# A change to a kernel

A Trainium2 kernel in Tile for eight cores. Each change is traced through the code before it is run; then its result is given, and at the end why.

## The inputs

From the reference program:

~~~python
D_MODEL = 1024
BATCH = 1
SEQ = 4096
DEPTH = 1
CHUNK = 64
Q_BLOCK = 128
FOX_HEADS = 8
FOX_HEAD_DIM = 64
FOX_WIDTH = FOX_HEADS * FOX_HEAD_DIM
RET_HEADS = 4
RET_HEAD_DIM = 128
RET_WIDTH = RET_HEADS * RET_HEAD_DIM
D_MIX = FOX_WIDTH + RET_WIDTH
SPLIT_SIZES = [FOX_WIDTH, FOX_WIDTH, FOX_WIDTH, FOX_WIDTH, FOX_HEADS, RET_WIDTH, RET_WIDTH, RET_WIDTH, RET_WIDTH]
D_IN = sum(SPLIT_SIZES)
ROPE_BASE = 10000.0
NORM_EPS = 1e-6
GN_EPS = 1e-5
kernel_name = "hybrid_fox_retention_block"
_drawn_inputs = setup_float32
def setup_float32(seed: int = 0) -> dict:
    key = jax.random.key(0)
    kx, kg1, kin, kfb, kout, kg2 = jax.random.split(key, 6)
    x = jax.random.normal(kx, (BATCH, SEQ, D_MODEL), jnp.float32)
    pre_norm_gain = 1.0 + 0.02 * jax.random.normal(kg1, (DEPTH, D_MODEL), jnp.float32)
    w_in = jax.random.normal(kin, (DEPTH, D_MODEL, D_IN), jnp.float32) * (D_MODEL ** -0.5)
    fox_forget_bias = jnp.linspace(1.0, 6.0, FOX_HEADS, dtype=jnp.float32)[None, :] + 0.01 * jax.random.normal(kfb, (DEPTH, FOX_HEADS), jnp.float32)
    w_out = jax.random.normal(kout, (DEPTH, D_MIX, D_MODEL), jnp.float32) * (D_MIX ** -0.5)
    post_norm_gain = 1.0 + 0.02 * jax.random.normal(kg2, (DEPTH, D_MODEL), jnp.float32)
    return {"x": x, "pre_norm_gain": pre_norm_gain, "w_in": w_in, "fox_forget_bias": fox_forget_bias, "w_out": w_out, "post_norm_gain": post_norm_gain}
def setup_float32(seed=0):
    import zlib
    import numpy as np
    out = dict(_drawn_inputs(seed))
    spreads = {}
    factors = {}
    for name, (base, spread) in spreads.items():
        noise = np.random.default_rng([zlib.crc32(name.encode()), seed]).standard_normal(out[name].shape)
        drawn = base * np.exp(spread * noise) if base else spread * noise
        out[name] = __import__('jax').numpy.asarray(drawn.astype(out[name].dtype))
    for name, factor in factors.items():
        out[name] = (out[name] * factor).astype(out[name].dtype)
    return out
def setup_inputs():
    return {k: jnp.asarray(v).astype(jnp.bfloat16) for k, v in setup_float32(0).items()}
~~~

## The kernel

This version passes the check below. Lines that stand in the diff are not repeated here, as marked.

~~~python
import numpy as np
import ml_dtypes
# ... lines 3 to 8 stand in the diff
)
BF = mybir.dt.bfloat16
F32 = mybir.dt.float32
ACT = mybir.ActivationFunctionType
ALU = mybir.AluOpType
AX = mybir.AxisListType
GROUPS = [list(range(8))]
NP_BF = ml_dtypes.bfloat16
AXES = ("core_a", "core_b", "hbm")
VW = 68
def input_shard_spec():
    return {"x": (None, AXES, None)}
def _tables():
    lg = np.log1p(-np.exp(np.linspace(np.log(1.0 / 32), np.log(1.0 / 512), 4)))
    inv = 1.0 / (10000.0 ** (np.arange(64) / 64.0))
    ang = np.arange(4096)[:, None] * inv[None, :]
    cos, sin = np.cos(ang), np.sin(ang)
    rope = np.stack([cos, -sin, sin], 1).reshape(8, 4, 128, 3, 64).transpose(0, 2, 1, 3, 4)
    rope = np.ascontiguousarray(rope.reshape(8, 128, 768)).astype(NP_BF)
    i = np.arange(128)
    sc = 128.0 ** -0.5
    dec = np.zeros((128, 4, 4, 128))
    for h in range(4):
        for d in range(4):
            m = np.exp(lg[h] * np.abs(128 * d + i[None, :] - i[:, None]))
            if d == 0:
                m = m * ((i[:, None] // 64) <= (i[None, :] // 64))
            dec[:, h, d, :] = m * sc
    dec = dec.reshape(128, 2048).astype(NP_BF)
    loc = np.arange(512)
    qdec = np.exp(lg[:, None] * (loc[None, :] + 1.0))
    qdec = np.broadcast_to(qdec.reshape(1, 2048), (128, 2048)).astype(NP_BF)
    kdec = np.exp(lg[None, None, :] * (511.0 - (np.arange(4)[None, :, None] * 128 + i[:, None, None]))) * sc
    kdec = kdec.reshape(128, 16).astype(np.float32)
    wst = np.zeros((8, 8, 4))
    for r in range(8):
        for s in range(r):
            wst[r, s] = np.exp(lg * 512.0 * (r - 1 - s))
    wst = np.broadcast_to(wst.reshape(8, 1, 32), (8, 128, 32)).astype(np.float32)
    tri = (i[:, None] <= i[None, :]).astype(NP_BF)
    ident = np.eye(128).astype(NP_BF)
    neg = np.where(i[:, None] > i[None, :], -1e30, 0.0).astype(NP_BF)
    ones = np.ones((128, 128)).astype(NP_BF)
    blk = np.zeros((128, 2))
    blk[:64, 0] = 1
    blk[64:, 1] = 1
    cst = np.concatenate([tri, ident, neg, ones, blk.astype(NP_BF)], axis=1)
    return rope, dec, np.ascontiguousarray(qdec), kdec, np.ascontiguousarray(wst), cst
def kernel(tc, ins, outs):
    nc = tc.nc
    out = outs[0]
    rope_np, dec_np, qdec_np, kdec_np, wst_np, cst_np = _tables()
    rope_d = nc.inline_tensor(rope_np, name="ropetab")
    dec_d = nc.inline_tensor(dec_np, name="dectab")
    qdec_d = nc.inline_tensor(qdec_np, name="qdectab")
    kdec_d = nc.inline_tensor(kdec_np, name="kdectab")
    wst_d = nc.inline_tensor(wst_np, name="wsttab")
    cst_d = nc.inline_tensor(cst_np, name="csttab")
    x = ins["x"][0]
    w_in = ins["w_in"][0].rearrange("(k p) c -> p k c", p=128)
    w_out = ins["w_out"][0].rearrange("(k p) c -> p k c", p=128)
    pid = nc.sync.partition_id()
    from contextlib import ExitStack
    with ExitStack() as es:
        cp = es.enter_context(tc.sbuf_pool(name="const", bufs=1))
        wk = es.enter_context(tc.sbuf_pool(name="work", bufs=2))
        pp = es.enter_context(tc.sbuf_pool(name="pt", bufs=3))
        ps_s = es.enter_context(tc.psum_pool(name="ps_s", bufs=2))
        ps_a = es.enter_context(tc.psum_pool(name="ps_a", bufs=1))
        ps_g = es.enter_context(tc.psum_pool(name="ps_g", bufs=2))
# ... lines 79 to 90 stand in the diff
            eng.dma_start(out=t[:], in_=w_in[:, :, c0:c0 + n])
            return t
        wfv = wload("wfv", 1024, 512, nc.sync)
        wff = wload("wff", 2048, 8, nc.gpsimd)
        fbb = T("fbb", [128, 8])
        nc.gpsimd.dma_start(out=fbb[:], in_=ins["fox_forget_bias"][0:1, :].broadcast_to([128, 8]))
        wfk = wload("wfk", 512, 512, nc.sync)
        wfq = wload("wfq", 0, 512, nc.sync)
        wrk = wload("wrk", 2568, 512, nc.sync)
        rope = T("rope", [128, 4, 3, 64])
        nc.sync.dma_start(out=rope[:], in_=rope_d[bass.ds(pid, 1)].rearrange("o p (t c d) -> p (o t) c d", t=4, c=3))
        kdec = T("kdec", [128, 4, 4], F32)
        nc.sync.dma_start(out=kdec[:], in_=kdec_d[:, :].rearrange("p (t h) -> p t h", t=4))
        wst = T("wst", [128, 8, 4], F32)
        nc.sync.dma_start(out=wst[:], in_=wst_d[bass.ds(pid, 1)].rearrange("o p (r h) -> p (o r) h", r=8))
        wrv = wload("wrv", 3080, 512, nc.sync)
        wrq = wload("wrq", 2056, 512, nc.sync)
        dec = T("dec", [128, 4, 512])
        nc.sync.dma_start(out=dec[:], in_=dec_d[:, :].rearrange("p (h c) -> p h c", h=4))
        qdec = T("qdec", [128, 4, 512])
        nc.sync.dma_start(out=qdec[:], in_=qdec_d[:, :].rearrange("p (h c) -> p h c", h=4))
        wfz = wload("wfz", 1536, 512, nc.sync)
        wrz = wload("wrz", 3592, 512, nc.sync)
        wo = T("wo", [128, 8, 1024])
        nc.sync.dma_start(out=wo[:], in_=w_out)
        g2b = T("g2b", [128, 1024])
        nc.sync.dma_start(out=g2b[:], in_=ins["post_norm_gain"][0:1, :].broadcast_to([128, 1024]))
        mhalf = T("mhalf", [128, 16], F32)
# ... lines 119 to 163 stand in the diff
        flf = fl[:].rearrange("p t h -> p (t h)")
        nc.scalar.activation(fa[:], flf, ACT.Abs)
        fe = T("fe", [128, 32], F32)
        nc.scalar.activation(fe[:], fa[:], ACT.Exp, scale=-1.0)
        fln = T("fln", [128, 32], F32)
        nc.scalar.activation(fln[:], fe[:], ACT.Ln, bias=1.0)
        logf = T("logf", [128, 4, 8], F32)
        nc.vector.scalar_tensor_tensor(out=logf[:].rearrange("p t h -> p (t h)"), in0=flf, scalar=0.0, in1=fln[:], op0=ALU.min, op1=ALU.subtract)
        lf_th = logf[:].rearrange("p t h -> p h t")
        nc.vector.tensor_copy(out=v_send[:, :, :, 65], in_=lf_th)
# ... lines 174 to 195 stand in the diff
            for c in range(2):
                nc.vector.tensor_tensor(out=a[:, :, c, :], in0=p4[:, :, c, :], in1=rope[:, t, 0:1, :].broadcast_to([128, 4, 64]), op=ALU.mult)
                nc.vector.tensor_tensor(out=bb[:, :, c, :], in0=p4[:, :, 1 - c, :], in1=rope[:, t, 1 + c:2 + c, :].broadcast_to([128, 4, 64]), op=ALU.mult)
            rot = wk.tile([128, 512], BF, name="rot")
            nc.vector.tensor_tensor(out=rot[:], in0=a[:].rearrange("p h c d -> p (h c d)"), in1=bb[:].rearrange("p h c d -> p (h c d)"), op=ALU.add)
# ... lines 201 to 293 stand in the diff
                nc.vector.reciprocal(rec[:], accs[hf][:, :, 64])
                nc.vector.tensor_tensor(out=o_send[:, 4 * hf:4 * hf + 4, :], in0=accs[hf][:, :, 0:64], in1=rec[:].unsqueeze(2).broadcast_to([128, 4, 64]), op=ALU.mult)
            o_recv = T(f"o_recv{b}", [128, 8, 64])
            tile_mesh_alltoall_device(tc, o_recv[:], o_send[:], replica_groups=GROUPS)
            o_recvs[b] = o_recv
        szr = T("szr", [128, 4, 512], tag="kdz")
        szf = T("szf", [128, 4, 512], tag="vsz")
        mixT = T("mixT", [128, 8, 512], tag="w", bufs=4)
        scd = T("scd", [128, 4, 1280], tag="p12")
        soff = (0, 512, 896, 1152)
# ... lines 304 to 413 stand in the diff
~~~

## The check

Each version is built for the chip and then run in the instruction-level simulator with its race detector on. The run must end, and the outputs must be finite and agree with the reference within bounds. A version can fail by a data race, a semaphore race, a deadlock, NaN or inf, wrong values, a read of memory that it has not written, or a refusal by the build. The simulator fills memory that was never written with NaN and refuses most reads of bytes that still belong to an earlier tile. Tile gives a tile its slot at its first write; tiles of one tag take their slots in the order in which the code first writes them, while other ready work may be reordered; a deadlock over slots is found when the kernel is built.

## Change 1, to the kernel above

~~~diff
--- before.py
+++ after.py
@@ -3,6 +3,11 @@
 import concourse.bass as bass
 import concourse.tile as tile
 from concourse import mybir
+from concourse.libnrt import (
+    PhysicalAddress,
+    get_dma_mask_from_physical,
+    logical_to_physical_core_id,
+)
 from concourse.kernels.custom_comms.mesh import (
     tile_mesh_allgather_device,
     tile_mesh_alltoall_device,
@@ -79,12 +84,13 @@
         def T(name, shape, dt=BF, tag="", bufs=None):
             return cp.tile(shape, dt, name=name, tag=tag or name, bufs=bufs)
         xin = T("xin", [128, 4, 1024])
+        cst = T("cst", [128, 514])
+        g1b = T("g1b", [128, 1024])
+        nc.scalar.dma_start(out=cst[:, 0:256], in_=cst_d[:, 0:256])
         for t in range(4):
-            (nc.sync if t % 2 == 0 else nc.scalar).dma_start(out=xin[:, t, :], in_=x[t * 128:(t + 1) * 128, :])
-        g1b = T("g1b", [128, 1024])
-        nc.sync.dma_start(out=g1b[:], in_=ins["pre_norm_gain"][0:1, :].broadcast_to([128, 1024]))
-        cst = T("cst", [128, 514])
-        nc.scalar.dma_start(out=cst[:], in_=cst_d[:, :])
+            nc.sync.dma_start(out=xin[:, t, :], in_=x[t * 128:(t + 1) * 128, :])
+        nc.scalar.dma_start(out=g1b[:], in_=ins["pre_norm_gain"][0:1, :].broadcast_to([128, 1024]))
+        nc.scalar.dma_start(out=cst[:, 256:514], in_=cst_d[:, 256:514])
         tri, ident, neg, ones = cst[:, 0:128], cst[:, 128:256], cst[:, 256:384], cst[:, 384:512]
         def wload(name, c0, n, eng):
             t = T(name, [128, 8, n], tag="w" if n == 512 else "", bufs=4 if n == 512 else None)
@@ -119,45 +125,82 @@
         nc.vector.memset(mhalf[:], -0.5)
         def rsqrt(o, i, n):
             nc.gpsimd.tensor_tensor(out=o, in0=i, in1=mhalf[:, 0:n], op=ALU.pow)
+        I32 = mybir.dt.int32
+        def rsqrt_dve(o, i, n):
+            yi = wk.tile([128, 4], I32, name="rsq_i")[:, 0:n]
+            ya = wk.tile([128, 4], F32, name="rsq_a")[:, 0:n]
+            yb = wk.tile([128, 4], F32, name="rsq_b")[:, 0:n]
+            nc.vector.tensor_scalar(yi, i.bitcast(I32), 1, None, op0=ALU.logical_shift_right)
+            nc.vector.tensor_scalar(yi, yi, -1, 0x5F3759DF, op0=ALU.mult, op1=ALU.add)
+            y = yi.bitcast(F32)
+            for it in range(3):
+                nc.vector.tensor_tensor(out=ya, in0=y, in1=y, op=ALU.mult)
+                nc.vector.scalar_tensor_tensor(out=yb, in0=ya, scalar=-0.5, in1=i, op0=ALU.mult, op1=ALU.mult)
+                dst = o if it == 2 else y
+                nc.vector.scalar_tensor_tensor(out=dst, in0=yb, scalar=1.5, in1=y, op0=ALU.add, op1=ALU.mult)
+        ENG = mybir.EngineType
+        es.enter_context(tc.manual_schedule(engines={ENG.PE, ENG.Activation, ENG.DVE, ENG.Pool}))
         xT = T("xT", [128, 8, 512])
-        for t in range(4):
-            ssq = wk.tile([128, 1], F32, name="ssq")
+        KT = T("KT", [66, 8, 512])
+        QT = T("QT", [66, 8, 512])
+        v_send = T("v_send", [128, 8, 4, VW], tag="vsz")
+        nc.gpsimd.memset(v_send[:, :, :, 64:VW], 1.0)
+        nc.gpsimd.memset(KT[64:66, :, :], 1.0)
+        one32 = T("one32", [128, 32], F32)
+        nc.vector.memset(one32[:], 1.0)
+        pf = ps_a.tile([128, 4, 8], F32, name="acc0")
+        nc.vector.memset(pf[:], 0.0)
+        warm = T("warm", [128, 1], F32)
+        nc.scalar.activation(warm[:], one32[:, 0:1], ACT.Square)
+        def proj_mm(p, w, t, ks=range(8)):
+            for k in ks:
+                nc.tensor.matmul(p[:], lhsT=xT[:, k, t * 128:(t + 1) * 128], rhs=w[:, k, :], start=(k == 0), stop=(k == 7))
+        def proj_nat(w, t):
+            p = ps_g.tile([128, 512], F32, name="g")
+            proj_mm(p, w, t)
+            return p
+        def norm_stat(t):
+            ssq = wk.tile([128, 1], F32, name="ssq", bufs=4)
             if t % 2 == 0:
                 sq = wk.tile([128, 1024], BF, name="sq", bufs=1)
                 nc.scalar.activation(sq[:], xin[:, t, :], ACT.Square, accum_out=ssq[:])
             else:
                 sqv = wk.tile([128, 1024], BF, name="y")
                 nc.vector.scalar_tensor_tensor(out=sqv[:], in0=xin[:, t, :], scalar=1.0, in1=xin[:, t, :], op0=ALU.mult, op1=ALU.mult, accum_out=ssq[:])
+            return ssq
+        def norm_scale(t, ssq):
             ms = wk.tile([128, 1], F32, name="ms")
             nc.vector.tensor_scalar(ms[:], ssq[:], 1.0 / 1024, 1e-6, op0=ALU.mult, op1=ALU.add)
             rstd = wk.tile([128, 1], F32, name="rstd")
             rsqrt(rstd[:], ms[:], 1)
             xs = wk.tile([128, 1024], BF, name="xs")
             nc.vector.scalar_tensor_tensor(out=xs[:], in0=xin[:, t, :], scalar=rstd[:], in1=g1b[:], op0=ALU.mult, op1=ALU.mult)
+            return xs
+        def norm_tr(t, xs):
             pt = ps_g.tile([128, 8, 128], BF, name="g")
             for k in range(8):
                 nc.tensor.transpose(pt[:, k, :], xs[:, k * 128:(k + 1) * 128], ident)
-            if t < 3:
-                nc.scalar.copy(out=xT[:, :, t * 128:(t + 1) * 128], in_=pt[:])
-            else:
-                nc.vector.tensor_copy(out=xT[:, :, t * 128:(t + 1) * 128], in_=pt[:])
-        QT = T("QT", [66, 8, 512])
-        KT = T("KT", [66, 8, 512])
-        nc.gpsimd.memset(KT[64:66, :, :], 1.0)
-        def proj_nat(w, t):
-            p = ps_g.tile([128, 512], F32, name="g")
-            for k in range(8):
-                nc.tensor.matmul(p[:], lhsT=xT[:, k, t * 128:(t + 1) * 128], rhs=w[:, k, :], start=(k == 0), stop=(k == 7))
-            return p
-        v_send = T("v_send", [128, 8, 4, VW], tag="vsz")
-        nc.gpsimd.memset(v_send[:, :, :, 64:68], 1.0)
-        pf = ps_a.tile([128, 4, 8], F32, name="acc0")
-        nc.vector.memset(pf[:], 0.0)
-        for t in range(4):
+            nc.scalar.copy(out=xT[:, :, t * 128:(t + 1) * 128], in_=pt[:])
+        def v_tile(t):
             for k in range(8):
                 nc.tensor.matmul(pf[:, t, :], lhsT=xT[:, k, t * 128:(t + 1) * 128], rhs=wff[:, k, :], start=False, stop=(k == 7), skip_group_check=True)
             p = proj_nat(wfv, t)
             nc.vector.tensor_copy(out=v_send[:, :, t, 0:64], in_=p[:].rearrange("p (h d) -> p h d", h=8))
+        sq0 = norm_stat(0)
+        sq2 = norm_stat(2)
+        xs0 = norm_scale(0, sq0)
+        norm_tr(0, xs0)
+        sq1 = norm_stat(1)
+        xs1 = norm_scale(1, sq1)
+        norm_tr(1, xs1)
+        xs2 = norm_scale(2, sq2)
+        norm_tr(2, xs2)
+        sq3 = norm_stat(3)
+        v_tile(0)
+        xs3 = norm_scale(3, sq3)
+        norm_tr(3, xs3)
+        for t in range(1, 4):
+            v_tile(t)
         fl = T("fl", [128, 4, 8], F32)
         nc.vector.tensor_tensor(out=fl[:], in0=pf[:], in1=fbb[:].unsqueeze(1).broadcast_to([128, 4, 8]), op=ALU.add)
         fa = T("fa", [128, 32], F32)
@@ -174,22 +217,21 @@
         nc.vector.tensor_tensor(out=v_send[:, :, :, 66], in0=lf_th, in1=v_send[:, :, :, 65], op=ALU.subtract)
         Vr = T("Vr", [128, 32, VW])
         tile_mesh_alltoall_device(tc, Vr[:].rearrange("p (r t) c -> p r (t c)", r=8), v_send[:].rearrange("p r t c -> p r (t c)"), replica_groups=GROUPS)
-        qk_send = T("qk_send", [64, 2, 8, 512], tag="big")
         for which, w in ((1, wfk), (0, wfq)):
+            qk_send = T(f"qk_send{which}", [64, 8, 512], tag="big", bufs=2)
             for m in range(4):
                 p = ps_g.tile([128, 512], F32, name="g")
                 for k in range(8):
                     nc.tensor.matmul(p[:], lhsT=w[:, k, m * 128:(m + 1) * 128], rhs=xT[:, k, :], start=(k == 0), stop=(k == 7))
                 sc = 1.0 if which else 0.125
-                nc.scalar.activation(qk_send[:, which, 2 * m, :], p[0:64, :], ACT.Copy, scale=sc)
-                nc.vector.tensor_scalar(qk_send[:, which, 2 * m + 1, :], p[64:128, :], sc, None, op0=ALU.mult)
-            tile_mesh_alltoall_device(tc, (KT if which else QT)[0:64], qk_send[:, which], replica_groups=GROUPS)
+                nc.scalar.activation(qk_send[:, 2 * m, :], p[0:64, :], ACT.Copy, scale=sc)
+                nc.vector.tensor_scalar(qk_send[:, 2 * m + 1, :], p[64:128, :], sc, None, op0=ALU.mult)
+            tile_mesh_alltoall_device(tc, (KT if which else QT)[0:64], qk_send[:], replica_groups=GROUPS)
         qT = T("qT", [128, 4, 512])
         kT = T("kT", [128, 4, 512])
         kd = T("kd", [128, 4, 512], tag="kdz")
         rv = T("rv", [128, 4, 512])
-        def ret_qk(which, w, t):
-            p = proj_nat(w, t)
+        def rope_mul(which, t, p):
             p4 = p[:].rearrange("p (h c d) -> p h c d", h=4, c=2)
             a = wk.tile([128, 4, 2, 64], BF, name="rota")
             bb = wk.tile([128, 4, 2, 64], BF, name="rotb")
@@ -201,93 +243,152 @@
             if which:
                 nc.vector.tensor_tensor(out=kd[:, t, :].rearrange("p (h d) -> p h d", h=4), in0=rot[:].rearrange("p (h d) -> p h d", h=4), in1=kdec[:, t, :].unsqueeze(2).broadcast_to([128, 4, 128]), op=ALU.mult)
             return rot
-        def ret_tr(which, t, rot):
+        def ret_tr(which, t, rot, eng):
             pt = ps_g.tile([128, 4, 128], BF, name="g")
             for h in range(4):
                 nc.tensor.transpose(pt[:, h, :], rot[:, h * 128:(h + 1) * 128], ident)
-            nc.vector.tensor_copy(out=(kT if which else qT)[:, :, t * 128:(t + 1) * 128], in_=pt[:])
+            dst = (kT if which else qT)[:, :, t * 128:(t + 1) * 128]
+            if eng == "act":
+                nc.scalar.copy(out=dst, in_=pt[:])
+            else:
+                nc.vector.tensor_copy(out=dst, in_=pt[:])
+        pn = ps_a.tile([128, 3, 32], F32, name="acc0")
+        hl = T("hl", [128, 2, 32])
+        rows = T("rows", [64, 128])
+        negc = T("negc", [128, 32], F32)
+        cg = T("cg", [128, 32], F32)
+        def c_mm():
+            pc = ps_g.tile([128, 2, 32], F32, name="g")
+            nc.vector.memset(pc[:], 0.0)
+            for a, m in ((0, tri), (1, ones)):
+                for c in (65, 66):
+                    nc.tensor.matmul(pc[:, a, :], lhsT=m, rhs=Vr[:, :, c], start=False, stop=(c == 66), skip_group_check=True)
+            cc = T("cc", [128, 2, 32], F32)
+            nc.vector.tensor_copy(out=cc[:], in_=pc[:])
+            incl = T("incl", [128, 32], F32)
+            nc.vector.tensor_tensor_scan(out=incl[:], data0=one32[:], data1=cc[:, 1, :], initial=0.0, op0=ALU.mult, op1=ALU.add)
+            nc.vector.tensor_tensor(out=cg[:], in0=incl[:], in1=cc[:, 1, :], op=ALU.subtract)
+            nc.vector.tensor_tensor(out=cg[:], in0=cg[:], in1=cc[:, 0, :], op=ALU.add)
+            nc.vector.tensor_scalar(negc[:], cg[:], -1.0, None, op0=ALU.mult)
+        def qk_prod(r):
+            prod = wk.tile([64, 2, 512], BF, name="xs")
+            nc.vector.tensor_tensor(out=prod[:], in0=QT[0:64, r:r + 2, :], in1=KT[0:64, r:r + 2, :], op=ALU.mult)
+            return prod
+        def qk_norm_mm(col, r, prod):
+            for i in range(8):
+                nc.tensor.matmul(pn[:, col, 4 * r + i:4 * r + i + 1], lhsT=prod[:, i // 4, (i % 4) * 128:(i % 4 + 1) * 128], rhs=ones[0:64, 0:1], start=False, stop=True, skip_group_check=True)
+        def r_rows():
+            rr = T("rr", [128, 32], F32)
+            nc.vector.tensor_tensor(out=rr[:], in0=cg[:], in1=pn[:, 0, :], op=ALU.subtract)
+            nc.vector.tensor_copy(out=hl[:, 0, :], in_=rr[:])
+            nc.vector.tensor_tensor(out=hl[:, 1, :], in0=rr[:], in1=hl[:, 0, :], op=ALU.subtract)
+        def r_put():
+            pr = ps_g.tile([64, 128], BF, name="g")
+            nc.tensor.transpose(pr[:], hl[:].rearrange("p a j -> p (a j)"), ident)
+            nc.vector.tensor_copy(out=rows[:], in_=pr[:])
+            for a in range(2):
+                nc.sync.dma_start(
+                    out=QT[64 + a:65 + a].rearrange("o r (t i) -> o (r t) i", t=4),
+                    in_=rows[32 * a:32 * a + 32, :])
         e_all = T("e_all", [128, 8, 512], tag="w", bufs=4)
+        prev = None
         for t in range(4):
-            rot = ret_qk(1, wrk, t)
+            rot = rope_mul(1, t, proj_nat(wrk, t))
+            if prev is not None:
+                ret_tr(1, t - 1, prev, "dve")
+            prev = rot
             p = proj_nat(wrv, t)
             nc.scalar.copy(out=rv[:, t, :], in_=p[:])
-            ret_tr(1, t, rot)
         pe = ps_a.tile([128, 4, 128], F32, name="acc1")
         nc.vector.memset(pe[:], 0.0)
-        for t in range(4):
-            for h in range(4):
-                nc.tensor.matmul(pe[:, h, :], lhsT=kd[:, t, h * 128:(h + 1) * 128], rhs=rv[:, t, h * 128:(h + 1) * 128], start=False, stop=(t == 3), skip_group_check=True)
-        e_send = T("e_send", [128, 512])
-        nc.vector.tensor_copy(out=e_send[:], in_=pe[:].rearrange("p h d -> p (h d)"))
-        tile_mesh_allgather_device(tc, e_all[:], e_send[:], "R p f -> S p R f", replica_groups=GROUPS)
-        pc = ps_g.tile([128, 2, 32], F32, name="g")
-        nc.vector.memset(pc[:], 0.0)
-        for a, m in ((0, tri), (1, ones)):
-            for c in (65, 66):
-                nc.tensor.matmul(pc[:, a, :], lhsT=m, rhs=Vr[:, :, c], start=False, stop=(c == 66), skip_group_check=True)
-        cc = T("cc", [128, 2, 32], F32)
-        nc.vector.tensor_copy(out=cc[:], in_=pc[:])
-        one32 = T("one32", [128, 32], F32)
-        nc.vector.memset(one32[:], 1.0)
-        incl = T("incl", [128, 32], F32)
-        nc.vector.tensor_tensor_scan(out=incl[:], data0=one32[:], data1=cc[:, 1, :], initial=0.0, op0=ALU.mult, op1=ALU.add)
-        cg = T("cg", [128, 32], F32)
-        nc.vector.tensor_tensor(out=cg[:], in0=incl[:], in1=cc[:, 1, :], op=ALU.subtract)
-        nc.vector.tensor_tensor(out=cg[:], in0=cg[:], in1=cc[:, 0, :], op=ALU.add)
-        negc = T("negc", [128, 32], F32)
-        nc.vector.tensor_scalar(negc[:], cg[:], -1.0, None, op0=ALU.mult)
-        pn = ps_g.tile([128, 32], F32, name="g")
-        for r in range(0, 8, 2):
-            prod = wk.tile([64, 2, 512], BF, name="xs")
-            nc.vector.tensor_tensor(out=prod[:], in0=QT[0:64, r:r + 2, :], in1=KT[0:64, r:r + 2, :], op=ALU.mult)
-            for i in range(8):
-                nc.tensor.matmul(pn[:, 4 * r + i:4 * r + i + 1], lhsT=prod[:, i // 4, (i % 4) * 128:(i % 4 + 1) * 128], rhs=ones[0:64, 0:1], start=True, stop=True, skip_group_check=True)
-        rr = T("rr", [128, 32], F32)
-        nc.vector.tensor_tensor(out=rr[:], in0=cg[:], in1=pn[:], op=ALU.subtract)
-        hl = T("hl", [128, 2, 32])
-        nc.vector.tensor_copy(out=hl[:, 0, :], in_=rr[:])
-        nc.vector.tensor_tensor(out=hl[:, 1, :], in0=rr[:], in1=hl[:, 0, :], op=ALU.subtract)
-        pr = ps_g.tile([64, 128], BF, name="g")
-        nc.tensor.transpose(pr[:], hl[:].rearrange("p a j -> p (a j)"), ident)
-        rows = T("rows", [64, 128])
-        nc.vector.tensor_copy(out=rows[:], in_=pr[:])
-        for a in range(2):
-            (nc.sync if a == 0 else nc.scalar).dma_start(
-                out=QT[64 + a:65 + a].rearrange("o r (t i) -> o (r t) i", t=4),
-                in_=rows[32 * a:32 * a + 32, :])
+        nc.vector.memset(pn[:], 0.0)
+        def e_mm():
+            for t in range(4):
+                for h in range(4):
+                    nc.tensor.matmul(pe[:, h, :], lhsT=kd[:, t, h * 128:(h + 1) * 128], rhs=rv[:, t, h * 128:(h + 1) * 128], start=False, stop=(t == 3), skip_group_check=True)
+            e_send = T("e_send", [128, 512])
+            nc.scalar.copy(out=e_send[:], in_=pe[:].rearrange("p h d -> p (h d)"))
+            tile_mesh_allgather_device(tc, e_all[:], e_send[:], "R p f -> S p R f", replica_groups=GROUPS)
+        p = proj_nat(wrq, 0)
+        ret_tr(1, 3, prev, "act")
+        e_mm()
+        rot = rope_mul(0, 0, p)
+        c_mm()
+        p = proj_nat(wrq, 1)
+        ret_tr(0, 0, rot, "act")
+        pr0 = qk_prod(0)
+        pr2 = qk_prod(2)
+        qk_norm_mm(0, 0, pr0)
+        qk_norm_mm(0, 2, pr2)
+        pr4 = qk_prod(4)
+        pr6 = qk_prod(6)
+        rot = rope_mul(0, 1, p)
+        p = proj_nat(wrq, 2)
+        qk_norm_mm(0, 4, pr4)
+        qk_norm_mm(0, 6, pr6)
+        r_rows()
+        ret_tr(0, 1, rot, "act")
+        rot = rope_mul(0, 2, p)
+        r_put()
+        p = proj_nat(wrq, 3)
+        ret_tr(0, 2, rot, "act")
+        rot3 = rope_mul(0, 3, p)
         o_recvs = [None] * 4
+        def units(b):
+            solo, pairs = [], []
+            for j in range(32):
+                rj, tj = divmod(j, 4)
+                rm = rj if tj <= b else rj + 1
+                if rm > 7:
+                    continue
+                (solo if rm < 4 else pairs).append((j, rm))
+            us = [[(j, rm, 0)] for j, rm in solo]
+            for i in range(0, len(pairs), 2):
+                us.append([(j, rm, 4 * a) for a, (j, rm) in enumerate(pairs[i:i + 2])])
+            return us
         def attention(b):
             acc0 = ps_a.tile([128, 4, 65], F32, name="acc0")
             acc1 = ps_a.tile([128, 4, 65], F32, name="acc1")
             nc.vector.memset(acc0[:], 0.0)
             nc.vector.memset(acc1[:], 0.0)
             accs = (acc0, acc1)
-            late = None
-            def av(j, rm, P):
-                for r in range(rm, 8):
-                    nc.tensor.matmul(accs[r // 4][:, r % 4, :], lhsT=P[:, r * 128:(r + 1) * 128], rhs=Vr[:, j, 0:65], start=False, stop=(j == 4 * r + b), skip_group_check=True)
-            for j in range(32):
-                rj, tj = divmod(j, 4)
-                rm = rj if tj <= b else rj + 1
-                if rm > 7:
-                    continue
-                st = ps_s.tile([128, 2, 512], F32, name="st")
-                lhs = KT[:, rj, tj * 128:(tj + 1) * 128]
-                for hf in range(2):
-                    r0, r1 = max(rm, 4 * hf), 4 * hf + 4
-                    if r0 >= r1:
-                        continue
-                    diag = tj == b and r0 <= rj < r1
-                    nc.tensor.matmul(st[:, hf, (r0 - 4 * hf) * 128:512], lhsT=lhs, rhs=QT[:, r0:r1, b * 128:(b + 1) * 128], start=True, stop=not diag, skip_group_check=True)
-                    if diag:
-                        nc.tensor.matmul(st[:, hf, (rj - 4 * hf) * 128:(rj - 4 * hf + 1) * 128], lhsT=ident, rhs=neg, start=False, stop=True, skip_group_check=True)
+            pend = []
+            def av(unit, P):
+                for j, rm, off in unit:
+                    sh = off if rm < 4 else off - 4
+                    for r in range(rm, 8):
+                        c0 = (r + sh) * 128
+                        nc.tensor.matmul(accs[r // 4][:, r % 4, :], lhsT=P[:, c0:c0 + 128], rhs=Vr[:, j, 0:65], start=False, stop=(j == 4 * r + b), skip_group_check=True)
+            def qk(unit):
+                st = ps_s.tile([128, 1024], F32, name="st")
                 P = pp.tile([128, 1024], BF, name="P")
-                nc.scalar.activation(P[:, rm * 128:1024], st[:].rearrange("p a c -> p (a c)")[:, rm * 128:1024], ACT.Exp, bias=negc[:, j:j + 1])
-                if late:
-                    av(*late)
-                late = (j, rm, P)
-                yield (8 - rm) * (66 + 36)
-            av(*late)
+                for j, rm, off in unit:
+                    rj, tj = divmod(j, 4)
+                    sh = off if rm < 4 else off - 4
+                    lhs = KT[:, rj, tj * 128:(tj + 1) * 128]
+                    for hf in range(2):
+                        r0, r1 = max(rm, 4 * hf), 4 * hf + 4
+                        if r0 >= r1:
+                            continue
+                        diag = tj == b and r0 <= rj < r1
+                        nc.tensor.matmul(st[:, (r0 + sh) * 128:(r1 + sh) * 128], lhsT=lhs, rhs=QT[:, r0:r1, b * 128:(b + 1) * 128], start=True, stop=not diag, skip_group_check=True)
+                        if diag:
+                            nc.tensor.matmul(st[:, (rj + sh) * 128:(rj + sh + 1) * 128], lhsT=ident, rhs=neg, start=False, stop=True, skip_group_check=True)
+                    c0, c1 = (rm + sh) * 128, (8 + sh) * 128
+                    nc.scalar.activation(P[:, c0:c1], st[:, c0:c1], ACT.Exp, bias=negc[:, j:j + 1])
+                return P
+            for u in units(b):
+                P = qk(u)
+                pend.append((u, P))
+                if len(pend) > 2:
+                    av(*pend.pop(0))
+                yield sum(8 - rm for _, rm, _ in u) * 102
+            for i, a in enumerate(pend):
+                if i < len(pend) - 1:
+                    av(*a)
+                    yield 300
+                else:
+                    av(*a)
             o_send = wk.tile([128, 8, 64], BF, name="o_send")
             for hf in range(2):
                 rec = wk.tile([128, 4], F32, name="rec")
@@ -304,110 +405,144 @@
         qg = T("qg", [128, 4, 512])
         ew = e_all
         def gate(w, g, t):
-            p = proj_nat(w, t)
+            p = ps_g.tile([128, 512], F32, name="g")
+            proj_mm(p, w, t, range(0, 4))
+            yield ("mid", 1050)
+            proj_mm(p, w, t, range(4, 8))
             th = wk.tile([128, 512], BF, name="th")
             nc.scalar.activation(th[:], p[:], ACT.Tanh, scale=0.5)
             nc.vector.scalar_tensor_tensor(out=g[:, t, :], in0=th[:], scalar=1.0, in1=p[:], op0=ALU.add, op1=ALU.mult)
+            yield 1050
         def to_mixT(src, e0, t):
             pt = ps_g.tile([128, 4, 128], BF, name="g")
             for h in range(4):
                 nc.tensor.transpose(pt[:, h, :], src[:, h * 128:(h + 1) * 128], ident)
             nc.vector.tensor_copy(out=mixT[:, e0:e0 + 4, t * 128:(t + 1) * 128], in_=pt[:])
-        def ret_out(t):
+        def ret_out(t, res):
             p = ps_g.tile([128, 4, 128], F32, name="g")
             nc.vector.memset(p[:], 0.0)
             for h in range(4):
                 for a in range(t + 1):
                     nc.tensor.matmul(p[:, h, :], lhsT=scd[:, h, soff[a] + (t - a) * 128:soff[a] + (t - a + 1) * 128], rhs=rv[:, a, h * 128:(h + 1) * 128], start=False, stop=False, skip_group_check=True)
                 nc.tensor.matmul(p[:, h, :], lhsT=qg[:, h, t * 128:(t + 1) * 128], rhs=ew[:, 0, h * 128:(h + 1) * 128], start=False, stop=True, skip_group_check=True)
+                if h == 1:
+                    yield ("mid", (t + 2) * 130)
             oret = wk.tile([128, 4, 128], F32, name="oret")
             nc.vector.tensor_copy(out=oret[:], in_=p[:])
             st6 = wk.tile([128, 4, 6], F32, name="st6")
             mv = wk.tile([128, 4, 2], F32, name="mv")
             for h in range(4):
                 nc.vector.bn_stats(st6[:, h, :], oret[:, h, :])
+            for h in range(4):
                 nc.vector.bn_aggr(mv[:, h, :], st6[:, h, :])
             ve = wk.tile([128, 4], F32, name="ve")
             nc.vector.tensor_scalar(ve[:], mv[:, :, 1], 1.0, 1e-5, op0=ALU.mult, op1=ALU.add)
             rs = wk.tile([128, 4], F32, name="rs")
-            rsqrt(rs[:], ve[:], 4)
+            rsqrt_dve(rs[:], ve[:], 4)
             on = wk.tile([128, 512], BF, name="on")
             for h in range(4):
                 nc.vector.tensor_scalar(on[:, h * 128:(h + 1) * 128], oret[:, h, :], mv[:, h, 0:1], rs[:, h:h + 1], op0=ALU.subtract, op1=ALU.mult)
             mr = wk.tile([128, 512], BF, name="mr")
             nc.vector.scalar_tensor_tensor(out=mr[:], in0=on[:], scalar=0.5, in1=szr[:, t, :], op0=ALU.mult, op1=ALU.mult)
-            return mr
+            res.append(mr)
+            yield (t + 2) * 130
+        ov = out[0].rearrange("(r t p) d -> t p r d", r=8, t=4)
+        def gather_y(t, y):
+            y_all = T("y_all", [128, 7, 1024], tag="big", bufs=2)
+            with tc.collective(replica_groups=GROUPS, shared_outs=[y_all[:]], sems=1, alternate_barrier_sems=True) as cc:
+                (recv,) = cc.sems
+                for arm in tc.SwitchCoreId([ENG.Pool, ENG.SP], n=128):
+                    rank = arm.logical % 8
+                    base = arm.logical - rank
+                    phys = [logical_to_physical_core_id(base + r, arm.node_id_4) for r in range(8)]
+                    if rank == 0:
+                        nc.sync.dma_start(out=ov[t][:, 0], in_=y[:])
+                        cc.wait_entry_barrier(synchronizes=[y_all[:]])
+                        cc.wait_inc(recv, sum(bin(get_dma_mask_from_physical(s, phys[0])).count("1") for s in phys[1:]), acquire=[y_all[:]])
+                        nc.sync.dma_start(out=ov[t][:, 1:8], in_=y_all[:])
+                    else:
+                        dst = PhysicalAddress.from_phys(phys[0], node_id=arm.node_id_4)
+                        cc.remote_dma(y_all[:, rank - 1, :], y[:], remote_sem=recv, pid=dst.pnc, routing_id=dst.rid, dma_engine_mask=get_dma_mask_from_physical(phys[rank], phys[0]))
         def out_tile(t):
             mf = wk.tile([128, 512], BF, name="mr")
             nc.vector.scalar_tensor_tensor(out=mf[:], in0=o_recvs[t][:].rearrange("p h d -> p (h d)"), scalar=0.5, in1=szf[:, t, :], op0=ALU.mult, op1=ALU.mult)
             to_mixT(mf, 0, t)
+            yield 260
             ph = []
             ss2 = wk.tile([128, 2], F32, name="ss2")
             for n in range(2):
                 p = ps_g.tile([128, 512], F32, name="g")
                 for e in (4, 5, 6, 7, 0, 1, 2, 3):
                     nc.tensor.matmul(p[:], lhsT=mixT[:, e, t * 128:(t + 1) * 128], rhs=wo[:, e, n * 512:(n + 1) * 512], start=(e == 4), stop=(e == 3))
+                    if e == 7:
+                        yield 1050
                 sq = wk.tile([128, 512], BF, name="sq", bufs=1)
                 nc.scalar.activation(sq[:], p[:], ACT.Square, accum_out=ss2[:, n:n + 1])
                 ph.append(p)
+                yield 1050
             ms = wk.tile([128, 1], F32, name="ms")
             nc.vector.tensor_tensor(out=ms[:], in0=ss2[:, 0:1], in1=ss2[:, 1:2], op=ALU.add)
             nc.vector.tensor_scalar(ms[:], ms[:], 1.0 / 1024, 1e-6, op0=ALU.mult, op1=ALU.add)
             rstd = wk.tile([128, 1], F32, name="rstd")
-            rsqrt(rstd[:], ms[:], 1)
+            rsqrt_dve(rstd[:], ms[:], 1)
             y = wk.tile([128, 1024], BF, name="y")
             for n in range(2):
                 yt = wk.tile([128, 512], F32, name="yt", bufs=1)
                 s = slice(n * 512, (n + 1) * 512)
                 nc.vector.scalar_tensor_tensor(out=yt[:], in0=ph[n][:], scalar=rstd[:], in1=g2b[:, s], op0=ALU.mult, op1=ALU.mult)
                 nc.vector.tensor_tensor(out=y[:, s], in0=yt[:], in1=xin[:, t, s], op=ALU.add)
-            y_all = T("y_all", [128, 8, 1024], tag="big")
-            tile_mesh_allgather_device(tc, y_all[:], y[:], "R p f -> S p R f", replica_groups=GROUPS)
-            ov = out[0].rearrange("(r t p) d -> t p r d", r=8, t=4)
-            nc.sync.dma_start(out=ov[t], in_=y_all[:])
+            gather_y(t, y)
         def fillers():
-            for t in range(4):
-                rot = ret_qk(0, wrq, t)
-                yield 2100
-                ret_tr(0, t, rot)
-                yield 260
-            nc.vector.tensor_tensor(out=qg[:], in0=qT[:], in1=qdec[:], op=ALU.mult)
-            for h in range(4):
+            ret_tr(0, 3, rot3, "dve")
+            yield 260
+            for h in range(4):
+                nc.vector.tensor_tensor(out=qg[:, h], in0=qT[:, h], in1=qdec[:, h], op=ALU.mult)
                 for a in range(4):
                     n = (4 - a) * 128
                     p = ps_g.tile([128, 512], F32, name="g")
                     nc.tensor.matmul(p[:, 0:n], lhsT=kT[:, h, a * 128:(a + 1) * 128], rhs=qT[:, h, a * 128:512], start=True, stop=True)
                     nc.vector.tensor_tensor(out=scd[:, h, soff[a]:soff[a] + n], in0=p[:, 0:n], in1=dec[:, h, 0:n], op=ALU.mult)
                     yield n / 1.95
-            nc.vector.tensor_tensor(out=ew[:].rearrange("p r (h d) -> p (r h) d", h=4), in0=e_all[:].rearrange("p r (h d) -> p (r h) d", h=4), in1=wst[:].rearrange("p r h -> p (r h)").unsqueeze(2).broadcast_to([128, 32, 128]), op=ALU.mult)
+            for c in range(4):
+                r2 = slice(2 * c, 2 * c + 2)
+                nc.vector.tensor_tensor(out=ew[:, r2].rearrange("p r (h d) -> p (r h) d", h=4), in0=e_all[:, r2].rearrange("p r (h d) -> p (r h) d", h=4), in1=wst[:, r2].rearrange("p r h -> p (r h)").unsqueeze(2).broadcast_to([128, 8, 128]), op=ALU.mult)
+                yield 0
             for n in (4, 2, 1):
                 nc.vector.tensor_tensor(out=ew[:, 0:n, :], in0=ew[:, 0:n, :], in1=ew[:, n:2 * n, :], op=ALU.add)
+                yield 0
+            mr = []
             for t in range(4):
-                gate(wrz, szr, t)
-                yield 2100
-                mr = ret_out(t)
-                yield (t + 2) * 280
-                gate(wfz, szf, t)
-                yield 2100
-                to_mixT(mr, 4, t)
+                yield from gate(wrz, szr, t)
+                yield from ret_out(t, mr)
+                yield from gate(wfz, szf, t)
+                to_mixT(mr[t], 4, t)
+                state["ret"] = t
                 yield 260
-        fl_it = fillers()
-        budget = 0.0
-        cnt = 0
+        from collections import deque
+        queue = deque([fillers()])
+        todo = []
+        state = {"budget": 0.0, "mid": False, "ret": -1}
+        def pump():
+            while state["budget"] > 0:
+                if todo and not state["mid"] and state["ret"] >= todo[0]:
+                    queue.appendleft(out_tile(todo.pop(0)))
+                if not queue:
+                    return
+                d = next(queue[0], None)
+                if d is None:
+                    queue.popleft()
+                    state["mid"] = False
+                else:
+                    state["mid"] = isinstance(d, tuple)
+                    state["budget"] -= d[1] if state["mid"] else d
+        RATIO = (0.45, 0.45, 0.45, 0.4)
         for b in range(4):
-            for c in attention(b):
-                cnt += 1
-                if b > 0 and cnt == 29 + 29 // 2 + 30 * (b - 1):
-                    out_tile(b - 1)
-                    budget -= 4500
-                budget += c * 0.85
-                while budget > 0 and fl_it is not None:
-                    d = next(fl_it, None)
-                    if d is None:
-                        fl_it = None
-                        break
-                    budget -= d
-        if fl_it is not None:
-            for _ in fl_it:
-                pass
-        out_tile(3)
+            for i, c in enumerate(attention(b)):
+                if b > 0 and i == (16 if b < 3 else 20):
+                    todo.append(b - 1)
+                state["budget"] += c * RATIO[b]
+                pump()
+        state["budget"] = 1e9
+        pump()
+        for _ in out_tile(3):
+            pass
~~~

### Trace

1. Hunks in order.
   - Imports: three core-id helpers.
   - Loads: `cst` is split at column 256; `xin` all on sync; `g1b` on scalar.
   - Head: `rsqrt_dve` (tags `rsq_i/a/b`), `manual_schedule` over PE, Activation, DVE, Pool; norm split into `norm_stat/scale/tr`; `ssq` gets `bufs=4`.
   - `qk_send` becomes two [64,8,512] tiles in tag "big", `bufs=2`.
   - Retention and forget code split into helpers; `pn` moves from "g" to "acc0".
   - Attention: units, `st` [128,1024], two-deep `pend`.
   - Tail: generators, `gather_y` with `y_all` [128,7,1024], `pump`.

2. Loads. `ident = cst[:, 128:256]` and `tri` lie in the first DMA (0:256); `neg`, `ones` and the block columns lie in 256:514. All 514 columns are written.

3. Norm order and slots. "xs" has two slots: xs0, xs1, then xs2 after `norm_tr(0, xs0)`, xs3 after `norm_tr(1, xs1)`. `sq` has one slot and both its writers are on ACT. `ssq` holds sq0, sq2, sq1, sq3 in four slots. `v_tile(0)` reads `xT[:, k, 0:128]`, written by `norm_tr(0)`. The memset of `pf` precedes its `start=False` matmuls. `warm` reads `one32` after its memset and nobody reads it. Closed.

4. `rsqrt_dve`. Does the integer step survive an fp32 ALU? The Trainium skill says that integer operands are converted and exact only below 2^24, while shifts are exact on the raw bits. The shift is alone in its instruction. `-1*yi + 0x5F3759DF` then rounds to the fp32 spacing, at most 128 (that of the constant near 1.6e9): about 1e-5 relative error in the seed. Three Newton steps `y*(1.5 - 0.5*i*y*y)` take a 3% seed to fp32 precision, and the last one writes `o`. The temporaries are 4 wide and n is 4 or 1. Values hold.

5. qk sends. Each `qk_send` has all 8 head slots written (2m, 2m+1 for m=0..3) before its alltoall. Two slots of "big" serve the two tiles.

6. PSUM banks: `st` is 4 KiB, 2 banks, times 2 = 4; "acc0", "acc1" 2; "g" 2. Total 8. `pn` is written after `pf` is read by `fl`, and freed by `r_rows` before the `acc0` of attention. The `pn` matmuls use `start=False` on distinct columns over a memset of 0: by the Trainium skill's PSUM page, zero is the seed that is right whether the bit is set or clear.

7. Could "g" (2 slots) deadlock with engines in program order? Allocation after the k loop, in order: wrq0, pt of `ret_tr(1,3)`, `pc`, wrq1, pt, wrq2, pt, and so on.
   - `pc` follows `rope_mul(0,0,p)` on DVE, which frees wrq0's slot.
   - wrq1 can take a slot once wrq0's tile and the pt of `ret_tr(1,3)` are released; the ACT copy frees the latter.
   - wrq2 can take the slot that the ACT copy of the pt of `ret_tr(0,0)` frees; the pt of `ret_tr(0,1)` needs `rope_mul(0,1,p)`, which on DVE follows `qk_prod(4)` and `qk_prod(6)`. Those need "xs" slots freed by `qk_norm_mm(0,0,...)` and `(0,2,...)`, which PE issues before wrq2.
   No cycle. "rot" likewise: `ret_tr(1, t-1, prev)` precedes the next allocation, and `ret_tr(0,2)` precedes `rope_mul(0,3)`.

8. Attention columns. Solo: `sh=0`, the two halves land in columns rm*128:512 and 512:1024. Pair: rm≥4, `hf=0` is skipped because r0≥r1; a=0 lands in (rm-4)*128:512, a=1 in rm*128:1024. Each bank gets one `start=True` matmul, then at most one `neg` with `start=False` on columns just written. `Exp` reads exactly c0:c1, and `av` reads `(r+sh)*128`, inside it. Units for b=0: 13 solo, 16 paired into 8; the pair count is 16 for every b, so no odd one is left.

9. `P` slots (3): on the 4th unit the pending list holds two, since `av(*pend.pop(0))` ran on the third. P3 reuses the slot of P0 after its matmuls on PE. `st` slots are freed by the ACT exp issued two units earlier. Closed.

10. `pump`: could an `out_tile` start while another holds a half-accumulated "g" tile? Inside `out_tile` the yields are not "mid", so a new `todo` entry could cut in. Budget sums: b=0 gives about 5778. At b=1, i=16 the total is about 10550; ret 0 is reached at 260+2626+2100+520+2100+260=7866, so `out_tile(0)` (4460) starts then and ends near 15000. `todo.append(1)` comes near 16700. `out_tile(1)` waits for ret 1 (13106+4460≈17570) and ends near 22000; `append(2)` comes near 23820. The runs do not overlap. ret 2 comes in the final pump; `out_tile(3)` follows the fillers. "mid" blocks insertion while `gate` or `ret_out` holds a partial "g" tile. A live `mr[t]` plus one `mf` fills two "mr" slots, no more.

11. Space. "big" grows from 16384 to 2*14336=28672. Const bytes: xin 8192, g1b 2048, cst 1028, w 32768, wff 128, fbb 16, rope 1536, kdec 64, wst 128, dec and qdec 8192, wo 16384, g2b 2048, mhalf 64, xT/QT/KT 24576, vsz 4352, one32 and warm 132, five fl-type tiles 640, Vr 4352, big 28672, qT/kT 8192, kdz 4096, rv 4096, hl and rows 384, five c tiles 768, e_send 1024, o_recv 4096, p12 10240, qg 4096: 172312. Work: sq 2048, y 4096, xs 4096, rota/rotb 4096, rot 2048, th 2048, oret 4096, on 2048, mr 2048, yt 2048, o_send 2048, so 30720, plus about 960 for small tiles. pt: 6144. Sum about 210136 against about 208 KiB. It fits by under 3 KiB; eight ranks in `y_all` would not have fitted.

12. `gather_y`. Ranks 1..7 write `y_all[:, rank-1, :]` on rank 0, seven disjoint blocks; `ov[t][:, 1:8]` takes them in rank order and `ov[t][:, 0]` takes the local `y`. The wait count sums the mask bits of all seven senders, so it passes only when all arrived. Is slot reuse guarded? y_all of t=2 reuses the slot of t=0. Rank 0 calls `cc.wait_entry_barrier(synchronizes=[y_all[:]])`; the senders call only `cc.remote_dma`. Whether `remote_dma` takes the entry barrier itself lies in the unprinted collective code. `shared_outs=[y_all[:]]` and `alternate_barrier_sems=True` name the buffer and the barrier, so the open point is not a shown fault.

13. Only rank 0 writes `out` now; earlier every rank did. Which core's output is compared is not printed. A second open point.

14. "w" slots: wfv, wfk, wfq, wrk, then wrv, wrq, wfz, wrz, `e_all`, `mixT`. `e_all` needs the slot of wrv, last read in the rv loop before `e_mm`; `mixT` needs that of wrq, last read before attention. `kdz`: `kd` is read in `e_mm` before `szr` is written. Closed. The `ew` chunks write in place over `e_all`, and the halving adds follow on DVE.

15. Weighing: no printed line gives a certain fault. The riskiest new access is the remote write into a reused `y_all` slot, ordered by the entry barrier of the collective that declares it in `shared_outs`; next the output written by rank 0 alone, then the narrow space margin. A pass is the forecast; a data race on `y_all` would be the likeliest failure.

Verdict before the run: it passes the check (chance of passing: 69 in 100).

### Result

The version passed the check.

## Why change 1 passed

A near version deadlocked:

~~~text
concourse.bass_interp.DeadlockException: Deadlock detected!
Tile g_1529 (needed by I-1530, InstMatmult from kernel.py::462) is waiting for a slot of tag 'g' (without tag= or offset=, a tile's tag is its name) of pool 'ps_g' (bufs=2); all of that tag's slots are held by g_1336, g_1412.
If the tiles on a line above must be live at the same time, raise bufs= for their tag or give some of them another tag.
Core 0, ins I-1531, InstMatmult from kernel.py::462 deadlocked waiting for instruction I-1530, InstMatmult from kernel.py::462 to start in instruction I-1531
[cut]
~~~

From that version to this one (the hunks that bear on the fault; 4 others are left out):

~~~diff
--- before.py
+++ after.py
@@ -395,5 +408,5 @@
             p = ps_g.tile([128, 512], F32, name="g")
             proj_mm(p, w, t, range(0, 4))
-            yield 1050
+            yield ("mid", 1050)
             proj_mm(p, w, t, range(4, 8))
             th = wk.tile([128, 512], BF, name="th")
@@ -413,6 +426,6 @@
                     nc.tensor.matmul(p[:, h, :], lhsT=scd[:, h, soff[a] + (t - a) * 128:soff[a] + (t - a + 1) * 128], rhs=rv[:, a, h * 128:(h + 1) * 128], start=False, stop=False, skip_group_check=True)
                 nc.tensor.matmul(p[:, h, :], lhsT=qg[:, h, t * 128:(t + 1) * 128], rhs=ew[:, 0, h * 128:(h + 1) * 128], start=False, stop=True, skip_group_check=True)
-                if h % 2:
-                    yield (t + 2) * 130
+                if h == 1:
+                    yield ("mid", (t + 2) * 130)
             oret = wk.tile([128, 4, 128], F32, name="oret")
             nc.vector.tensor_copy(out=oret[:], in_=p[:])
@@ -503,21 +517,28 @@
                 yield from gate(wfz, szf, t)
                 to_mixT(mr[t], 4, t)
+                state["ret"] = t
                 yield 260
-                yield ("retdone", t)
         from collections import deque
         queue = deque([fillers()])
-        state = {"budget": 0.0, "wait": {}}
+        todo = []
+        state = {"budget": 0.0, "mid": False, "ret": -1}
         def pump():
-            while state["budget"] > 0 and queue:
+            while state["budget"] > 0:
+                if todo and not state["mid"] and state["ret"] >= todo[0]:
+                    queue.appendleft(out_tile(todo.pop(0)))
+                if not queue:
+                    return
                 d = next(queue[0], None)
                 if d is None:
                     queue.popleft()
-                elif not isinstance(d, tuple):
-                    state["budget"] -= d
+                    state["mid"] = False
+                else:
+                    state["mid"] = isinstance(d, tuple)
+                    state["budget"] -= d[1] if state["mid"] else d
         RATIO = (0.45, 0.45, 0.45, 0.4)
         for b in range(4):
             for i, c in enumerate(attention(b)):
                 if b > 0 and i == (16 if b < 3 else 20):
-                    queue.appendleft(out_tile(b - 1))
+                    todo.append(b - 1)
                 state["budget"] += c * RATIO[b]
                 pump()
~~~

The easiest place to break is tag "g" of `ps_g`, two slots, once the fillers and `out_tile` become generators that `pump` interleaves while PE runs in program order. `out_tile` keeps both its "g" tiles live in `ph` until `yt` is computed. A `gate` or `ret_out` stopped halfway holds a third "g" tile whose remaining matmuls or readers come later in the engines' order.

The near version did that: `ret_out` yielded under `if h % 2`, so also at h=3, before the `tensor_copy` to `oret`, and `queue.appendleft(out_tile(b - 1))` put the new generator in front at once. Its message says tile g_1529, needed by an InstMatmult, waits while g_1336 and g_1412 hold all slots of 'g'. Counted from the hunk headers (offset 13 before `out_tile`, 14 after it), line 462 is the matmul in the `for e` loop of `out_tile`. There `out_tile` keeps at most one "g" tile of its own, `ph[0]`, while it asks for the next, so the other holder is the tile of the filler it cut into.

Here the half-done points yield `("mid", 1050)` and `("mid", (t + 2) * 130)`, the second yield of `ret_out` comes after the copy to `oret`, `pump` stores the mark in `state["mid"]`, and a new `out_tile` enters only under `if todo and not state["mid"] and state["ret"] >= todo[0]`. So every filler tile has its last matmul and its readers issued before `out_tile` asks for slots. The test on `state["ret"]` also keeps `out_tile(t)` behind `to_mixT(mr[t], 4, t)`. A slot is freed only after its tile's last access; the message shows that both slots were still held.

The near diff also changes `rsqrt` and adds `alternate_barrier_sems=True`; the printed part of the deadlock message names neither.

On a chip. No chip run of this version is shown, and a pass in the simulator leaves that open.

The trace in hindsight. Step 10 comes nearest: it asks whether an `out_tile` could start while another holds a "g" tile, and names the "mid" guard.

Step 10 is false in "b=0 gives about 5778": it counts two yields of 300, but `pend` holds two entries when the units end and only the first of them yields. The 13 solo units cover 8+4(7+6+5)=80 blocks and the 8 pairs 4(4+3+2+1)=40, total 120; 120·102·0.45=5508, plus 300·0.45=135, gives 5643. The later totals are too high by 135 for each finished b: about 10420, 16430 and 23420 in place of 10550, 16700 and 23820. The `out_tile` runs still do not overlap, so the conclusion stands.

Steps 12 and 13 rested on unprinted code; the pass settles both for the simulator only.

To carry over. When generators sharing a small PSUM tag are interleaved in a fixed engine order, check at each yield which slots are held by a tile whose remaining matmuls or readers come later, and what keeps another generator from starting there.
